# A change to a kernel

A Trainium2 kernel in raw Bass. Each change is traced through the code before it is run; then its result is given, and at the end why.

## The inputs

From the reference program:

~~~python
D_MODEL = 2048
BATCH = 1
SEQ = 256
DEPTH = 1
MIX_WIDTH = D_MODEL
ATTN_WIDTH = MIX_WIDTH // 2
LRU_WIDTH = MIX_WIDTH - ATTN_WIDTH
HEAD_DIM = 64
N_Q_HEADS = ATTN_WIDTH // HEAD_DIM
N_KV_HEADS = 4
Q_PER_KV = N_Q_HEADS // N_KV_HEADS
WINDOW = 128
BLOCK = 128
ROPE_THETA = 10000.0
LRU_BLOCK = 64
N_LRU_BLOCKS = LRU_WIDTH // LRU_BLOCK
CONV_WIDTH = 4
CONV_PAD_LEFT = 2
CONV_PAD_RIGHT = CONV_WIDTH - 1 - CONV_PAD_LEFT
LRU_C = 8.0
PEER_HEADS = 8
PEER_QDIM = 256
PEER_HALF = PEER_QDIM // 2
N_KEYS = 128
N_EXPERTS = N_KEYS * N_KEYS
PEER_TOPK = 16
PEER_CHUNK = 128
EPS = 1e-6
NEG = -1e30
Q_COLS = N_Q_HEADS * HEAD_DIM
KV_COLS = N_KV_HEADS * HEAD_DIM
IN_COLS = Q_COLS + 2 * KV_COLS + 2 * LRU_WIDTH
DEPTH_2 = 2
N_A_LAYERS = DEPTH_2 // 2
N_B_LAYERS = DEPTH_2 - N_A_LAYERS
SSD_EXPAND = 2
SSD_D_INNER = SSD_EXPAND * D_MODEL
SSD_HEAD_DIM = 64
SSD_N_HEADS = SSD_D_INNER // SSD_HEAD_DIM
SSD_N_GROUPS = 8
SSD_HEADS_PER_GROUP = SSD_N_HEADS // SSD_N_GROUPS
def setup_inputs(seed=0):
    out = dict(first_inputs(seed))
    for name, value in second_inputs(seed + 1).items():
        if name != "x":
            out[name + "_2"] = value
    return out
def setup_inputs(seed=0):
    import zlib
    import numpy as np
    out = dict(_drawn_inputs(seed))
    spreads = {}
    factors = {'sink': 8.0,
     'fwd_ba': 8.0,
     'fwd_bx': 8.0,
     'bwd_ba': 8.0,
     'bwd_bx': 8.0,
     'g_attn_out': 4.927,
     'g_lru_out': 5.356,
     'g_ffn': 8.0,
     'ada_b_2': 6.647,
     'ln_g_2': 3.938,
     'ln_b_2': 4.016,
     'a_conv_b_2': 8.0,
     'a_D_2': 8.0,
     'a_norm_g_2': 8.0}
    for name, (base, spread) in spreads.items():
        noise = np.random.default_rng([zlib.crc32(name.encode()), seed]).standard_normal(out[name].shape)
        drawn = base * np.exp(spread * noise) if base else spread * noise
        out[name] = __import__('jax').numpy.asarray(drawn.astype(out[name].dtype))
    for name, factor in factors.items():
        out[name] = (out[name] * factor).astype(out[name].dtype)
    return out
~~~

## The kernel

This version passes the check below. Parts that the changes do not touch are left out, as marked.

~~~python
from contextlib import ExitStack
import numpy as np
import concourse.bass as bass
from concourse import mybir
ALU = mybir.AluOpType
ACT = mybir.ActivationFunctionType
AX = mybir.AxisListType
F32 = mybir.dt.float32
F32R = mybir.dt.float32r
BF16 = mybir.dt.bfloat16
U32 = mybir.dt.uint32
ds = bass.ds
P = 128
S = 256
TT = S // P
D = 2048
KC = D // P
TILE = 1024
# ... lines 19 to 25 left out
LC = LRU // P
PH = 8
# ... lines 28 to 30 left out
EB = NK // QUARTERS
ADA = 512
# ... lines 33 to 35 left out
BC = XC + 2 * SG
DG, DH = 3, 8
# ... lines 38 to 46 left out
PC = Columns()
for _name, _w in [
    ("g_mix", KC), ("g_ffn", KC), ("g_final", KC), ("ln_g", KC), ("ln_b", KC), ("g_attn", LC), ("g_lru", LC),
# ... lines 50 to 56 stand in the diff
for _name, _w in [("ident", P), ("ones", P), ("iota", P), ("iota16", TOPK)]:
# ... lines 58 to 64 left out
STREAM = [
# ... lines 66 to 70 left out
FIRST_BODY = {}
BODIES = 0
for _name, _n in STREAM:
    FIRST_BODY[_name] = BODIES
    BODIES += _n
NB = dict(STREAM)
# ... lines 77 to 90 left out
        self.eng, self.sem, self.n = eng, sem, 0
# ... lines 92 to 95 left out
    def post(self, instruction):
        instruction.then_inc(self.sem, 1)
        self.n += 1
    def wait(self, back=0):
        n = self.n - back
        self.eng.wait_ge(self.sem, n if self.offset is None else self.offset + n)
# ... lines 102 to 111 left out
def build(nc, a, out):
    ctx = ExitStack()
    with ctx:
# ... lines 115 to 119 left out
        def sem(name):
            if name not in names:
                names[name] = ctx.enter_context(nc.semaphore(name))
            return names[name]
        PS = psum("PS", [P, 8, 512])
        X = sb("X", [P, TT, D])
# ... lines 126 to 137 left out
        xt_hi, xt_lo = xt[:, :, 0, :], xt[:, :, 1, :]
        raw = sb("raw", [P, 4, TILE])
        w_hi = sb("w_hi", [P, 4, TILE], F32R)
        w_lo = sb("w_lo", [P, 4, TILE], F32R)
        sc = sb("sc", [P, 4, S], F32, for_sc)
        for_sc.close()
        st_hi = sb("st_hi", [P, 2, S], F32R)
        st_lo = sb("st_lo", [P, 2, S], F32R)
        cc = sb("cc", [P, CC.n])
        pc = sb("pc", [P, PC.n])
        gain = sb("gain", [P, KC])
        diag = sb("diag", [P, TT, P])
        xtmp = sb("xtmp", [P, 2, S])
        second_half = xtmp
# ... lines 152 to 158 stand in the diff
        rr = sb("rr", [P, 2, LC, S], F32, mixer)
# ... lines 160 to 191 left out
        hid0 = sb("hid0", [P, EB, S], F32, peer)
        route = ExitStack()
        pqT = sb("pqT", [P, 2 * PH, S], F32, route)
# ... lines 195 to 205 left out
        route.close()
# ... lines 207 to 212 stand in the diff
        hot2_gate = sb("hot2_gate", [P, 2, 3, 4, EB, 2], BF16, experts)
# ... lines 214 to 221 left out
        row = sb("row", [P, D], F32, final)
# ... lines 223 to 234 left out
        xbc = sb("xbc", [P, BC, S], F32, ssd)
# ... lines 236 to 246 left out
        cbuf = sb("cbuf", [P, 2, S], F32, stepping)
# ... lines 248 to 271 left out
        k2T = sb("k2T", [P, DG * DH, S], F32, dil)
# ... lines 273 to 278 left out
        ada_k = sb("ada_k", [P, 3, ADA], F32, segments)
        ada_acc_k = sb("ada_acc_k", [P, 3, ADA], F32, segments)
# ... lines 281 to 283 left out
        last = ExitStack()
# ... lines 285 to 295 left out
        hi_done, lo_done, tile_used = sem("hi_done"), sem("lo_done"), sem("tile_used")
# ... lines 297 to 299 left out
        xt_turned, xt_hi_done, xt_lo_done = sem("xt_turned"), sem("xt_hi_done"), sem("xt_lo_done")
        act_free, dve_free = sem("act_free"), sem("dve_free")
        ACT_BLOCKS = {"gate": 0, "w_pq": 8, "up0": 24, "up1": 56, "up2": 88, "up3": 120, "z": 152, "k2": 184, "q2": 208}
        DVE_BLOCKS = {"rec": 0, "xbc": 8}
        WIDE = {"w_pq": 0, "xbc": 16, "k2": 64}
        CHUNKS = {"down0": 0, "down1": 64, "down2": 128, "down3": 192, "a_out": 256}
        z_bank = (7, 4)
        SCORES_AT = (3, 5, 7, 9, 10, 12, 13, 14)
# ... lines 308 to 318 stand in the diff
            return (first if s < 2 else second)[:, s % 2, :]
# ... lines 320 to 395 left out
            def low(body, u):
                pool.wait_ge(hi_done, 4 * body + u + 1)
                pool.tensor_tensor(w_lo[:, u, :], raw[:, u, :], w_hi[:, u, :].bitcast(F32), ALU.subtract)\
                    .then_inc(lo_done, 1)
# ... lines 400 to 428 left out
            pool.dma_start(row[:, :], a["rows"][0].partition_broadcast(P)).then_inc(sem("rows_loaded"), 16)
# ... lines 430 to 457 left out
                pool.dma_start(a_rows[:, r, :], a["rows"][1 + r].partition_broadcast(P)).then_inc(sem("rows_loaded"), 16)
            pool.dma_start(cd[:, :], a["cd"]).then_inc(sem("distances_loaded"), 16)
            with pool.Fori(0, 16) as k:
                ada_tiles("kv2", k, ada_k)
# ... lines 462 to 468 left out
        def _(pe):
            def three(o, w_h, w_l, x_h, x_l, start, stop):
                pe.matmul(o, w_h, x_h, start=start, stop=False, skip_group_check=True)
                pe.matmul(o, w_h, x_l, start=False, stop=False, skip_group_check=True)
                return pe.matmul(o, w_l, x_h, start=False, stop=stop, skip_group_check=True)
            def spare_products(n, bank, x=xt_hi[:, KC - 1, :]):
                for _ in range(n):
                    pe.matmul(PS[:, bank, 0:S], x[:, 0:P], x, start=True, stop=True,
                              skip_group_check=True)
            def wide_pair(b, w_h, w_l, k):
                both = xt[:, k, :, :].rearrange("p a s -> p (a s)")
                if k < KC - 1:
                    pe.matmul(PS[:, b, :], w_h, both, start=k == 0, stop=False, skip_group_check=True)
                    return pe.matmul(PS[:, b, 0:S], w_l, xt_hi[:, k, :], start=False, stop=False, skip_group_check=True)
                pe.matmul(PS[:, b, 0:S], w_l, xt_hi[:, k, :], start=False, stop=False, skip_group_check=True)
                return pe.matmul(PS[:, b, :], w_h, both, start=False, stop=True, skip_group_check=True)
            def wide_block(name, j, b):
                for h in range(2):
                    u = 2 * b + h
                    pe.wait_ge(lo_done, 4 * j + (4 * FIRST_BODY[name] + u + 1))
                    for k in range(8):
                        w = slice(k * P, k * P + P)
                        last = wide_pair(b, w_hi[:, u, w], w_lo[:, u, w], 8 * h + k)
                    last.then_inc(tile_used, 1)
            def block_product(name, j, b, o, source=(xt_hi, xt_lo)):
                for h in range(2):
                    u = 2 * b + h
                    pe.wait_ge(lo_done, 4 * j + (4 * FIRST_BODY[name] + u + 1))
                    for k in range(8):
                        w = slice(k * P, k * P + P)
                        last = three(o, w_hi[:, u, w], w_lo[:, u, w],
                                     source[0][:, 8 * h + k, :], source[1][:, 8 * h + k, :],
                                     h == 0 and k == 0, h == 1 and k == 7)
                    last.then_inc(tile_used, 1)
            def channel_blocks(name, free, before):
                with pe.Fori(0, NB[name]) as j:
# ... lines 505 to 543 stand in the diff
                    last = three(PS[0:SHEADS, 2, 0:S], w_dt_hi[:, k, :], w_dt_lo[:, k, :], xt_hi[:, k, :], xt_lo[:, k, :],
                                 k == 0, k == KC - 1)
                last.then_inc(sem("dt_product"), 1)
            def token_columns(tiles, body0, bank0, kpt, after=None, source=(xt_hi, xt_lo)):
                n = 16 // kpt
                for i in range(n):
                    pe.wait_ge(lo_done, tiles + (body0 * 4 + i + 1))
                    for kk in range(kpt):
                        k = i * kpt + kk
                        for tt in range(TT):
                            for g in range(2 // kpt):
# ... lines 555 to 560 left out
                                last = pe.matmul(o, source[0][:, k, t], w_lo[:, u, c:c + 512],
                                                 start=False, stop=k == KC - 1)
# ... lines 563 to 582 stand in the diff
                pe.matmul(PS[:, 7, 0:S], wbd[:, 0, 0, :], wbd[:, 0, 0:2, :].rearrange("p a b -> p (a b)"),
                          start=True, stop=True, skip_group_check=True)
# ... lines 585 to 593 stand in the diff
                pe.wait_ge(dve_free, 2 + DVE_BLOCKS["rec"] + 2 * pair + 2)
# ... lines 595 to 685 left out
            def out_tile(t, rows=range(TT)):
# ... lines 687 to 690 left out
                for tt in rows:
                    for g in range(2):
# ... lines 693 to 698 left out
                        last = pe.matmul(o, y_hi[:, m, t_], w_lo[:, t % 4, c], start=False, stop=m == 15,
# ... lines 700 to 706 stand in the diff
                                     yn[:, tt, c * P:c * P + P], diag[:, tt, :], start=True, stop=True)
                if c % 2:
                    last.then_inc(sem("y_turned"), 1)
            pe.wait_ge(act_free, 2 + ACT_BLOCKS["gate"] + 8)
# ... lines 711 to 721 left out
# ... lines 722 to 731 stand in the diff
                    pe.wait_ge(sem("halves_added"), 2 + WIDE["w_pq"] + 16)
# ... lines 733 to 743 left out
                pe.wait_ge(sem("halves_added"), WIDE["w_pq"] + 16 + b + 1)
# ... lines 745 to 864 left out
# ... lines 865 to 872 stand in the diff
            def turn_steps():
# ... lines 874 to 879 left out
            def turn_group(g):
                bank = 0 if g else 5
# ... lines 882 to 902 left out
            def first_group():
# ... lines 904 to 911 stand in the diff
# ... lines 912 to 990 left out
# ... lines 991 to 998 stand in the diff
                if c >= 4:
                    pe.wait_ge(xt_lo_done, 4 * KC + c - 3)
                for tt in range(TT):
                    last = pe.transpose(PS[:, 4 + c % 4, tt * P:tt * P + P], X[:, tt, c * P:c * P + P], ident)
                last.then_inc(xt_turned, 1)
            for g in range(2 * DG):
                if g >= 2:
                    pe.wait_ge(sem("v2_out"), g - 1)
                def between(i):
# ... lines 1008 to 1106 left out
        def _(act):
            def high(body, u, first=False):
                act.wait_ge(raw_loaded[u], 16 * (body + 1))
# ... lines 1110 to 1120 stand in the diff
                            half_out(name, 2 * j + u // 2, u // 2).then_inc(sem("half_out"), 1)
                            act.sem_inc(act_free, 1)
                        high(j + FIRST_BODY[name] + 1, u)
            def bodies(name, evac=None, start=0, n=None, last=False):
                n = NB[name] if n is None else n
                with act.Fori(start, start + n) as j:
                    for u in range(4):
                        if not last:
                            high(j + FIRST_BODY[name] + 1, u)
# ... lines 1130 to 1153 stand in the diff
            def first_root():
                act.activation(stat[:, 10:11], stat[:, 11:12], ACT.Sqrt)
            act.sem_inc(act_free, 2)
            act.wait_ge(sem("root_operand"), 1)
            first_root()
            for tt in range(TT):
                act.wait_ge(x_loaded[tt], 16)
                act.activation(PS[:, 0:4, :].rearrange("p b n -> p (b n)"), X[:, tt, :], ACT.Square,
                               accum_out=stat[:, tt:tt + 1]).then_inc(sem("x_squared"), 1)
                act.wait_ge(sem("x_squared"), tt + 1)
            act.wait_ge(params_loaded, 16)
            root(stat[:, 2:4], stat[:, 0:2], 1.0 / D, "eps").then_inc(sem("rms_root"), 1)
# ... lines 1166 to 1172 stand in the diff
            act.wait_ge(sem("spl_done"), 1)
# ... lines 1174 to 1220 left out
                                   bias=pc[:, PC["tiny"]:PC["tiny"] + 1]).then_inc(sem("root_done"), 1)
# ... lines 1222 to 1272 left out
            root(stat[:, 2:4], stat[:, 0:2], 1.0 / QC, "eps").then_inc(sem("rms_root"), 1)
# ... lines 1274 to 1296 left out
                    root(rstdb[:, 0, :], PS[:, 7, 0:S], 1.0 / LRU, "eps").then_inc(sem("lru_root"), 1)
# ... lines 1298 to 1302 left out
            high(f + 7, 2)
            half_squares(1, 1)
# ... lines 1305 to 1311 stand in the diff
                one(hid0, i), PS[:, b, 0:S], ACT.Gelu_apprx_tanh).then_inc(act_free, 1)
            for tt in range(TT):
# ... lines 1314 to 1316 left out
                act.activation(hid0[:, tt, :], PS[:, tt, 0:S], ACT.Gelu_apprx_tanh).then_inc(act_free, 1)
# ... lines 1318 to 1388 left out
            root(stat[:, 2:4], stat[:, 0:2], 1.0 / D, "eps").then_inc(sem("rms_root"), 1)
# ... lines 1390 to 1407 stand in the diff
                        silu(2 * j + (u - 2), u - 2)
            def decay_steps(n):
# ... lines 1410 to 1412 left out
                e, row = ex[:, n % 4, :], decay_rows[:, n % 4, :]
# ... lines 1414 to 1416 left out
            def first_decay_steps():
                act.wait_ge(sem("dtn_done"), 1)
                decay_steps(0)
# ... lines 1420 to 1426 stand in the diff
                .then_inc(sem("dt_exp"), 1)
            with act.Fori(1, 8) as j:
# ... lines 1429 to 1490 left out
                        .then_inc(sem("gates_out"), 1)
# ... lines 1492 to 1503 stand in the diff
                act.wait_ge(tile_used, 4 * f + 8 * g + 8)
                if g == 0:
                    act.wait_ge(sem("x4_done"), 1)
                bank = 2 * (g % 2)
# ... lines 1508 to 1570 left out
            root(stat[:, 6:8], moments[:, :, 1], 1.0, "ln_eps").then_inc(sem("ln_root"), 1)
        @block.vector
        def _(dve):
            link = Chain(dve, dve_link)
            def low(body, u):
                dve.wait_ge(hi_done, 4 * body + u + 1)
                dve.tensor_tensor(w_lo[:, u, :], raw[:, u, :], w_hi[:, u, :].bitcast(F32), ALU.subtract)\
                    .then_inc(lo_done, 1)
            def bodies(name, evac=None, start=0, n=None):
                n = NB[name] if n is None else n
                with dve.Fori(start, start + n) as j:
                    if evac:
                        link.loop_from(j, start, evac.links * 2)
                    for u in range(4):
                        low(j + FIRST_BODY[name] + 1, u)
                        if evac and u % 2 == 1:
                            dve.wait_ge(tile_used, 4 * j + (4 * FIRST_BODY[name] + u + 1))
# ... lines 1588 to 1631 stand in the diff
                        dve.wait_ge(xt_hi_done, KC * n + c + 1)
                    dve.tensor_tensor(xt_lo[:, c, :], xtmp[:, c % 2, :], xt_hi[:, c, :].bitcast(F32), ALU.subtract)\
                        .then_inc(xt_lo_done, 1)
            def row_norms(n):
                dve.wait_ge(sem("rms_root"), n)
# ... lines 1637 to 1643 stand in the diff
                    link(dve.reciprocal(t1, t1))
# ... lines 1645 to 1662 left out
            def convolve(o, src, weight, centre, bias=None):
                if bias is None:
                    link(dve.tensor_scalar(o, src, weight(centre), None, ALU.mult))
                else:
                    link(dve.tensor_scalar(o, src, weight(centre), bias, ALU.mult, ALU.add))
                for t in range(4):
                    d = t - centre
                    if d < 0:
                        link(dve.scalar_tensor_tensor(o[:, -d:S], src[:, 0:S + d], weight(t), o[:, -d:S], ALU.mult, ALU.add))
                    if d > 0:
                        link(dve.scalar_tensor_tensor(o[:, 0:S - d], src[:, d:S], weight(t), o[:, 0:S - d], ALU.mult, ALU.add))
            dve.memset(stat[:, 11:12], 1.0).then_inc(sem("root_operand"), 1)
            dve.sem_inc(dve_free, 2)
            dve.sem_inc(sem("halves_added"), 2)
            dve.wait_ge(consts_loaded, 16)
            dve.wait_ge(params_loaded, 16)
            row_norms(1)
# ... lines 1680 to 1686 stand in the diff
            def recurrent(i, b):
                convolve(one(convT, i), PS[:, b, 0:S], lambda t: pc[:, ds(4 * i + (PC["conv_w"] + t), 1)], 2,
                         pc[:, ds(i + PC["conv_b"], 1)])
                dve.sem_inc(dve_free, 1)
# ... lines 1691 to 1825 left out
# ... lines 1826 to 1839 stand in the diff
                link.wait()
# ... lines 1841 to 1843 left out
                link.wait()
# ... lines 1845 to 1928 left out
            def ada_product(stage, k, slot, buffer, acc):
                n = ADA_LOADS[stage, slot]
                dve.wait_ge(sem(f"ada_loaded{slot}"), 16 * k + 16 * (n + 1))
                dve.wait_ge(sem(f"ada_used{slot}"), k + (n + 1))
                dve.scalar_tensor_tensor(acc[:, slot, :], buffer[:, slot, :], silu_c[:, ds(k, 1)], acc[:, slot, :],
                                         ALU.mult, ALU.add).then_inc(sem(f"ada_used{slot}"), 1)
# ... lines 1935 to 2041 left out
                dve.wait_ge(tile_used, 4 * FIRST_BODY["xbc"])
# ... lines 2043 to 2058 left out
            dve.wait_ge(act_free, 2 + ACT_BLOCKS["up3"] + EB)
# ... lines 2060 to 2062 left out
            dve.tensor_tensor(stat[:, 0:2], stat[:, 0:2], stat[:, 14:16], ALU.add).then_inc(sem("sums_added"), 1)
# ... lines 2064 to 2098 stand in the diff
            convolved_body(1)
# ... lines 2100 to 2233 left out
            A_PARTS = ((0, 1024, 0, 2), (1024, 512, 4, 1), (1536, 512, 6, 1))
# ... lines 2235 to 2285 left out
            dve.wait_ge(sem("ln_root"), 1)
# ... lines 2287 to 2306 stand in the diff
                    link(last)
                else:
                    last.then_inc(sem("x4_done"), 1)
            def product_bodies(name, start, end, first_k):
                with dve.Fori(start, end) as j:
                    if name in WIDE:
                        link.loop_from(j, start, 2)
                    for u in range(4):
# ... lines 2315 to 2317 left out
                        if u:
# ... lines 2319 to 2325 stand in the diff
            product_bodies("k2", 6, 12, 0)
# ... lines 2327 to 2329 left out
            def shifted(c):
                dve.wait_ge(xt_turned, 4 * KC + c + 1)
                if c >= 2:
                    dve.wait_ge(xt_lo_done, 4 * KC + c - 1)
                link.post(dve.tensor_scalar(xtmp[:, c % 2, :], PS[:, 4 + c % 4, 0:S], mod[:, 64 + c:65 + c],
                                            mod[:, 48 + c:49 + c], ALU.mult, ALU.add))
# ... lines 2336 to 2520 left out
    pc = np.zeros((P, PC.n), f)
# ... lines 2522 to 2585 left out
~~~

## The check

Each version is built for the chip and then run in the instruction-level simulator with its race detector on. The run must end, and the outputs must be finite and agree with the reference within bounds. A version can fail by a data race, a semaphore race, a deadlock, NaN or inf, wrong values, a read of memory that it has not written, or a refusal by the build. The simulator fills memory that was never written with NaN and refuses most reads of bytes that still belong to an earlier tile.

## Change 1, to the kernel above

~~~diff
--- before.py
+++ after.py
@@ -50,7 +50,7 @@
     ("conv_w", 4 * LC), ("conv_b", LC), ("gate_b", 4 * LC), ("lam", 2 * LC),
     ("ada_b", 96), ("cond", KC), ("a_conv_w", 4 * BC), ("a_conv_b", BC),
     ("norm_g", XC), ("skip", XC), ("dt_bias", 1), ("a_log", 1),
-    ("eps", 1), ("ln_eps", 1), ("tiny", 1), ("rstd3", TT),
+    ("eps", 1), ("ln_eps", 1), ("tiny", 1),
 ]:
     PC.add(_name, _w)
 CC = Columns()
@@ -152,7 +152,6 @@
         stat = sb("stat", [P, 16])
         silu_c = sb("silu_c", [P, KC])
         mod = sb("mod", [P, 96])
-        rstd3 = pc[:, PC["rstd3"]:PC["rstd3"] + TT]
         ident = cc[:, CC["ident"]:CC["ident"] + P]
         ones = cc[:, CC["ones"]:CC["ones"] + P]
         mixer = ExitStack()
@@ -207,6 +206,7 @@
         experts = ExitStack()
         hid1 = sb("hid1", [P, EB, S], F32, experts)
         hid = [hid0, hid1]
+        x_rows = hid0[:, 0:16, :].rearrange("p (t c) s -> p t (c s)", t=TT)
         hot1 = sb("hot1", [P, 2, 4, NK, 2], BF16, experts)
         iota2 = sb("iota2", [P, NK, 2], BF16, experts)
         hot2 = sb("hot2", [P, 2, 4, EB, 2], BF16, experts)
@@ -308,11 +308,16 @@
         TURN_AT = tuple(s + 2 for s in SCORES_AT)
         PROBS_AT = SCORES_AT[:1] + tuple(max(s, t) for s, t in zip(SCORES_AT[1:], TURN_AT))
         VALUES_AT = tuple(t + 1 for t in TURN_AT)
-        PIECE_AT = {0: 0, 1: 1, 4: 2, 8: 3}
+        ROWS_AT = {0: (0, 1), 3: (2,), 6: (3,)}
+        PAIR_BANKS = {"w_pq": (6, 7), "xbc": (5, 6), "k2": (6, 7)}
+        TURN_BANKS = {"w_pq": (0, 1, 2, 3, 4, 5), "xbc": (0, 1, 2, 3, 4, 7), "k2": (0, 1, 2, 3, 4, 5)}
+        TURNS = {"w_pq": 1, "xbc": 2, "k2": 3}
         POOL_BODIES = 12
         GATE_UNITS = [(kind, pair) for kind in (0, 2, 1, 3) for pair in range(LC // 2)]
         dve_link = sem("dve_link")
         block = ctx.enter_context(nc.Block())
+        def turned_at(name, c):
+            return PS[:, TURN_BANKS[name][c % 6], 0:S]
         def one(tensor, i):
             return tensor[:, ds(i, 1), :].rearrange("p a s -> p (a s)")
         def st(first, second, s):
@@ -505,39 +510,68 @@
                     for b in range(2):
                         pe.wait_ge(free, 2 * j + before + b + 1)
                         block_product(name, j, b, PS[:, b, 0:S])
-            def turned_blocks(name, free, before, n, between=()):
-                def product(j, b):
-                    if name in WIDE:
-                        wide_block(name, j, b)
-                    else:
-                        block_product(name, j, b, PS[:, b, 0:S])
+            def first_blocks():
                 for h in range(2):
-                    pe.wait_ge(lo_done, 4 * FIRST_BODY[name] + h + 1)
+                    pe.wait_ge(lo_done, 4 * FIRST_BODY["rec"] + h + 1)
                     for k in range(8):
-                        pe.wait_ge(xt_lo_done, KC * n + max(8 * h + k, 8) + 1)
+                        pe.wait_ge(xt_lo_done, max(8 * h + k, 8) + 1)
                         w = slice(k * P, k * P + P)
-                        if name in WIDE:
-                            last = wide_pair(0, w_hi[:, h, w], w_lo[:, h, w], 8 * h + k)
-                        else:
-                            last = three(PS[:, 0, 0:S], w_hi[:, h, w], w_lo[:, h, w],
-                                         xt_hi[:, 8 * h + k, :], xt_lo[:, 8 * h + k, :],
-                                         h == 0 and k == 0, h == 1 and k == 7)
+                        last = three(PS[:, 0, 0:S], w_hi[:, h, w], w_lo[:, h, w],
+                                     xt_hi[:, 8 * h + k, :], xt_lo[:, 8 * h + k, :],
+                                     h == 0 and k == 0, h == 1 and k == 7)
                     last.then_inc(tile_used, 1)
-                pe.wait_ge(free, before + 2)
-                product(0, 1)
-                start = 1
+                pe.wait_ge(dve_free, DVE_BLOCKS["rec"] + 2)
+                block_product("rec", 0, 1, PS[:, 1, 0:S])
+                with pe.Fori(1, NB["rec"]) as j:
+                    for b in range(2):
+                        pe.wait_ge(dve_free, 2 * j + DVE_BLOCKS["rec"] + b + 1)
+                        block_product("rec", j, b, PS[:, b, 0:S])
+            def turned_pair(name, rows):
+                n = TURNS[name]
+                def turn_chunk(c):
+                    if c % 4 == 0:
+                        pe.wait_ge(sem("rows_scaled"), 4 * n + c // 4 - 3)
+                        pe.wait_ge(sem("rows_scaled_too"), 4 * n + c // 4 - 3)
+                    if c >= 6:
+                        pe.wait_ge(xt_lo_done, KC * n + c - 5)
+                    for tt in range(TT):
+                        last = pe.transpose(turned_at(name, c)[:, tt * P:tt * P + P], rows[:, tt, c * P:c * P + P], ident)
+                    last.then_inc(xt_turned, 1)
+                def chunk_products(c):
+                    h = c // 8
+                    if c % 8 == 0:
+                        pe.wait_ge(lo_done, 4 * FIRST_BODY[name] + h + 3)
+                    pe.wait_ge(xt_lo_done, KC * n + c + 1)
+                    w = slice(c % 8 * P, c % 8 * P + P)
+                    for b in range(2):
+                        u = 2 * b + h
+                        last = wide_pair(PAIR_BANKS[name][b], w_hi[:, u, w], w_lo[:, u, w], c)
+                        if b == 0 and c % 8 == 7:
+                            last.then_inc(tile_used, 1)
+                    if c == KC - 1:
+                        last.then_inc(tile_used, 2)
+                for c in range(6):
+                    turn_chunk(c)
+                for c in range(KC):
+                    chunk_products(c)
+                    if c + 6 < KC:
+                        turn_chunk(c + 6)
+            def wide_blocks(name, free, before, between=()):
+                for b in range(2):
+                    wide_block(name, 1, b)
+                start = 2
                 for end, work in between:
                     if end > start:
                         with pe.Fori(start, end) as j:
                             for b in range(2):
                                 pe.wait_ge(free, 2 * j + before + b + 1)
-                                product(j, b)
+                                wide_block(name, j, b)
                     work()
-                    start = end
+                    start = max(start, end)
                 with pe.Fori(start, NB[name]) as j:
                     for b in range(2):
                         pe.wait_ge(free, 2 * j + before + b + 1)
-                        product(j, b)
+                        wide_block(name, j, b)
             def step_product():
                 pe.wait_ge(sem("w_dt_split"), 2)
                 for k in range(KC):
@@ -563,20 +597,13 @@
                     last.then_inc(tile_used, 1)
                     if after:
                         after(i)
-            def turn(n, by=None):
+            def first_turn():
                 for c in range(KC):
                     if c >= 8:
-                        pe.wait_ge(xt_lo_done, KC * n + c - 7)
-                    if n == 3 and c % 4 == 0:
-                        spare_products(8 if c else 28, c % 8, st_hi[:, 0, :])
-                        pe.wait_ge(sem("x_normed"), c // 4 + 1)
-                        pe.wait_ge(sem("x_normed_too"), c // 4 + 1)
+                        pe.wait_ge(xt_lo_done, c - 7)
                     for tt in range(TT):
-                        o, x = PS[:, c % 8, tt * P:tt * P + P], X[:, tt, c * P:c * P + P]
-                        if by:
-                            last = pe.matmul(o, x, by(tt), start=True, stop=True)
-                        else:
-                            last = pe.transpose(o, x, ident)
+                        last = pe.matmul(PS[:, c % 8, tt * P:tt * P + P], X[:, tt, c * P:c * P + P], diag[:, tt, :],
+                                         start=True, stop=True)
                     last.then_inc(xt_turned, 1)
             pe.wait_ge(sem("bd_zero"), 1)
             for _ in range(9):
@@ -585,9 +612,9 @@
             pe.wait_ge(consts_loaded, 16)
             for tt in range(TT):
                 pe.wait_ge(x_loaded[tt], 16)
-            pe.wait_ge(sem("diag_done"), 1)
-            turn(0, lambda tt: diag[:, tt, :])
-            turned_blocks("rec", dve_free, DVE_BLOCKS["rec"], 0)
+            pe.wait_ge(sem("rstd_done"), 1)
+            first_turn()
+            first_blocks()
             pe.wait_ge(sem("bd_loaded"), 128)
             def gate_unit(n):
                 kind, pair = GATE_UNITS[n]
@@ -700,7 +727,7 @@
                                          skip_group_check=True)
                 return last
             spare_products(22, 7)
-            pe.wait_ge(sem("diag_done"), 2)
+            pe.wait_ge(sem("rstd_done"), 2)
             for c in range(LC):
                 for tt in range(TT):
                     last = pe.matmul(PS[:, 4 + c // 2, (c % 2) * S + tt * P:(c % 2) * S + tt * P + P],
@@ -722,10 +749,9 @@
             pe.wait_ge(sem("x_half"), 3)
             spare_products(28, 4)
             pe.wait_ge(sem("x1_done"), 1)
-            pe.wait_ge(sem("diag_done"), 3)
-            turn(1, lambda tt: diag[:, tt, :])
+            turned_pair("w_pq", x_rows)
             pe.wait_ge(act_free, 2 + ACT_BLOCKS["w_pq"])
-            turned_blocks("w_pq", sem("halves_added"), WIDE["w_pq"], 1)
+            wide_blocks("w_pq", sem("halves_added"), WIDE["w_pq"])
             pe.wait_ge(sem("keys_loaded"), 16)
             def score_keys(tt):
                 if tt == 0:
@@ -865,8 +891,7 @@
             down_stage(3, 0, False, 3)
             pe.wait_ge(sem("x_half"), 7)
             spare_products(28, 4)
-            pe.wait_ge(sem("diag_done"), 4)
-            turn(2, lambda tt: diag[:, tt, :])
+            turned_pair("xbc", X)
             def step_and_modulation():
                 step_product()
                 ada_sum("down3", 3, acc_down)
@@ -904,8 +929,8 @@
                 pe.wait_ge(sem("conv_read"), 2 + XC + SG + 1)
                 turn_group(0)
                 cb_group(0)
-            turned_blocks("xbc", dve_free, DVE_BLOCKS["xbc"], 2,
-                          ((1, step_and_modulation), (6, turn_steps), (22, first_group)))
+            step_and_modulation()
+            wide_blocks("xbc", dve_free, DVE_BLOCKS["xbc"], ((6, turn_steps), (22, first_group)))
             pe.wait_ge(sem("mod_done"), 7)
             def y_pair(b):
                 g = b // 4
@@ -991,8 +1016,9 @@
             norm_tile(63, (0,)).then_inc(sem("first_rows"), 1)
             norm_tile(62, (1,)).then_inc(tile_used, 1)
             norm_tile(63, (1,)).then_inc(tile_used, 1)
-            turn(3)
-            turned_blocks("k2", sem("halves_added"), WIDE["k2"], 3)
+            spare_products(28, 7, st_hi[:, 0, :])
+            turned_pair("k2", X)
+            wide_blocks("k2", sem("halves_added"), WIDE["k2"])
             ada_sum("a_out", 3, ada_acc_a)
             pe.wait_ge(sem("halves_added"), 2 + WIDE["k2"] + 24)
             def turn_shifted(c):
@@ -1110,11 +1136,17 @@
                 if not first:
                     act.wait_ge(tile_used, 4 * body + u - 3)
                 act.activation(w_hi[:, u, :], raw[:, u, :], ACT.Copy).then_inc(hi_done, 1)
-            def half_out(name, i, b):
+            def half_out(name, i, b, bank=None):
                 act.wait_ge(sem("halves_added"), i + (WIDE[name] + 1))
-                return act.activation(second_half[:, b, :], PS[:, b, S:2 * S], ACT.Copy)
+                return act.activation(second_half[:, b, :], PS[:, b if bank is None else bank, S:2 * S], ACT.Copy)
             def wide_bodies(name):
-                with act.Fori(0, NB[name]) as j:
+                for b in range(2):
+                    act.wait_ge(tile_used, 4 * FIRST_BODY[name] + 2 * b + 2)
+                    half_out(name, b, b, PAIR_BANKS[name][b]).then_inc(sem("half_out"), 1)
+                    act.sem_inc(act_free, 1)
+                    high(FIRST_BODY[name] + 1, b + 1)
+                high(FIRST_BODY[name] + 1, 3)
+                with act.Fori(1, NB[name]) as j:
                     for u in range(4):
                         if u % 2 == 1:
                             act.wait_ge(tile_used, 4 * (j + FIRST_BODY[name]) + u + 1)
@@ -1130,24 +1162,31 @@
                         if evac and u % 2 == 1:
                             act.wait_ge(tile_used, 4 * (j + FIRST_BODY[name]) + u + 1)
                             evac(2 * j + u // 2, u // 2)
-            def turned(n, scale, bias=None, ahead=None):
+            def first_turned(ahead):
                 for c in range(KC):
-                    if ahead:
-                        ahead(c)
-                    act.wait_ge(xt_turned, KC * n + c + 1)
-                    act.activation(xt_hi[:, c, :], PS[:, c % 8, 0:S], ACT.Identity, scale=scale(c),
-                                   bias=bias(c) if bias else 0.0).then_inc(xt_hi_done, 1)
-            def balanced(n, scale, bias, ahead=None):
+                    ahead(c)
+                    act.wait_ge(xt_turned, c + 1)
+                    act.activation(xt_hi[:, c, :], PS[:, c % 8, 0:S], ACT.Identity,
+                                   scale=pc[:, PC["g_mix"] + c:PC["g_mix"] + c + 1]).then_inc(xt_hi_done, 1)
+            def scaled_rows(name, rows, c):
+                for piece in ROWS_AT.get(c, ()):
+                    columns = slice(piece * 512, piece * 512 + 512)
+                    act.activation(rows[:, 0, columns], X[:, 0, columns], ACT.Copy, scale=stat[:, 12:13])\
+                        .then_inc(sem("rows_scaled"), 1)
+            def high_ahead(name, c):
+                if c == 14:
+                    high(FIRST_BODY[name] + 1, 0)
+            def balanced(name, scale, bias, ahead):
+                n = TURNS[name]
                 for c in range(KC):
-                    if ahead:
-                        ahead(c)
+                    ahead(c)
                     act.wait_ge(xt_turned, KC * n + c + 1)
                     if c % 2:
                         if c > 1:
                             act.wait_ge(xt_lo_done, KC * n + c - 1)
-                        act.activation(xtmp[:, 1, :], PS[:, c % 8, 0:S], ACT.Identity, scale=scale[:, c:c + 1],
+                        act.activation(xtmp[:, 1, :], turned_at(name, c), ACT.Identity, scale=scale[:, c:c + 1],
                                        bias=bias[:, c:c + 1]).then_inc(sem("xt_full"), 1)
-                    act.activation(xt_hi[:, c, :], PS[:, c % 8, 0:S], ACT.Identity, scale=scale[:, c:c + 1],
+                    act.activation(xt_hi[:, c, :], turned_at(name, c), ACT.Identity, scale=scale[:, c:c + 1],
                                    bias=bias[:, c:c + 1]).then_inc(xt_hi_done, 1)
             def root(o, i, scale, eps):
                 return act.activation(o, i, ACT.Sqrt, scale=scale, bias=pc[:, PC[eps]:PC[eps] + 1])
@@ -1166,7 +1205,7 @@
             def first_high(c):
                 if c % 4 == 2:
                     high(0, c // 4, first=True)
-            turned(0, lambda c: pc[:, PC["g_mix"] + c:PC["g_mix"] + c + 1], ahead=first_high)
+            first_turned(first_high)
             act.wait_ge(sem("lam_ready"), 1)
             act.activation(spl[:, 1, :], spl[:, 1, :], ACT.Exp).then_inc(sem("lam_exp"), 1)
             bodies("rec")
@@ -1305,7 +1344,13 @@
             act.wait_ge(sem("sums_added"), 1)
             root(stat[:, 2:4], stat[:, 0:2], 1.0 / D, "eps").then_inc(sem("rms_root"), 1)
             high(f + 7, 3)
-            turned(1, lambda c: pc[:, PC["g_ffn"] + c:PC["g_ffn"] + c + 1])
+            act.wait_ge(sem("rstd_done"), 3)
+            for c in range(KC):
+                scaled_rows("w_pq", x_rows, c)
+                high_ahead("w_pq", c)
+                act.wait_ge(xt_turned, KC + c + 1)
+                act.activation(xt_hi[:, c, :], turned_at("w_pq", c), ACT.Identity,
+                               scale=pc[:, PC["g_ffn"] + c:PC["g_ffn"] + c + 1]).then_inc(xt_hi_done, 1)
             wide_bodies("w_pq")
             act.activation(silu_c[:, :], pc[:, PC["cond"]:PC["cond"] + KC], ACT.Silu).then_inc(sem("silu_c_done"), 1)
             first_gelu = lambda i, b: act.activation(
@@ -1390,18 +1435,23 @@
             high(FIRST_BODY["xbc"], 3)
             act.wait_ge(sem("mod_done"), 6)
             act.wait_ge(sem("gain_done"), 1)
-            balanced(2, gain, mod[:, 0:KC])
+            act.wait_ge(sem("rstd_done"), 4)
+            def final_rows(c):
+                scaled_rows("xbc", X, c)
+                high_ahead("xbc", c)
+            balanced("xbc", gain, mod[:, 0:KC], final_rows)
             act.sem_inc(sem("conv_read"), 2)
             def silu(i, b):
                 act.wait_ge(sem("conv_done"), i + 1)
                 act.activation(one(xbc, i), cbuf[:, b, :], ACT.Silu,
                                bias=pc[:, ds(i + PC["a_conv_b"], 1)]).then_inc(sem("conv_read"), 1)
-            def convolved_body(j, ahead=None):
+            def convolved_body(j, ahead=None, banks=(0, 1)):
                 for u in range(4):
                     if u % 2 == 1:
                         act.wait_ge(tile_used, 4 * j + (4 * FIRST_BODY["xbc"] + u + 1))
-                        half_out("xbc", 2 * j + u // 2, u // 2).then_inc(sem("half_out"), 1)
-                    high(j + (FIRST_BODY["xbc"] + 1), u)
+                        half_out("xbc", 2 * j + u // 2, u // 2, banks[u // 2]).then_inc(sem("half_out"), 1)
+                    if banks == (0, 1) or u:
+                        high(j + (FIRST_BODY["xbc"] + 1), u)
                     if ahead and u == 3:
                         ahead()
                     if u >= 2:
@@ -1420,7 +1470,7 @@
                 decay_steps(1)
             act.wait_ge(sem("w_dt_loaded"), 32)
             act.activation(w_dt_hi[:, :, :], w_dt[:, :, :], ACT.Copy).then_inc(sem("w_dt_high"), 1)
-            convolved_body(0)
+            convolved_body(0, banks=PAIR_BANKS["xbc"])
             act.wait_ge(sem("dt_abs"), 1)
             act.activation(dtp[:, 0, :], dtt[:, 0, :], ACT.Exp).then_inc(sem("dt_exp"), 1)
             act.activation(stat[0:SHEADS, 12:13], pc[0:SHEADS, PC["a_log"]:PC["a_log"] + 1], ACT.Exp)\
@@ -1492,12 +1542,13 @@
             act.wait_ge(sem("ln_moments"), 1)
             root(stat[:, 6:8], a_moments[:, :, 1], 1.0, "ln_eps").then_inc(sem("ln_root"), 1)
             act.wait_ge(sem("ln_scale"), 1)
-            def normed_columns(c):
-                if c in PIECE_AT:
-                    columns = slice(PIECE_AT[c] * 512, PIECE_AT[c] * 512 + 512)
+            def normed_rows(c):
+                for piece in ROWS_AT.get(c, ()):
+                    columns = slice(piece * 512, piece * 512 + 512)
                     act.activation(X[:, 0, columns], X[:, 0, columns], ACT.Identity, scale=stat[:, 8:9], bias=stat[:, 2:3])\
-                        .then_inc(sem("x_normed"), 1)
-            balanced(3, pc[:, PC["ln_g"]:PC["ln_g"] + KC], pc[:, PC["ln_b"]:PC["ln_b"] + KC], normed_columns)
+                        .then_inc(sem("rows_scaled"), 1)
+                high_ahead("k2", c)
+            balanced("k2", pc[:, PC["ln_g"]:PC["ln_g"] + KC], pc[:, PC["ln_b"]:PC["ln_b"] + KC], normed_rows)
             wide_bodies("k2")
             f = FIRST_BODY["v2"]
             def values_out(g):
@@ -1588,44 +1639,33 @@
                             evac(2 * j + u // 2, u // 2)
                 if evac:
                     link.end(n)
-            def halves_added(name, o, i, b):
+            def halves_added(name, o, i, b, bank=None):
                 dve.wait_ge(sem("half_out"), i + (WIDE[name] + 1))
-                link(dve.tensor_tensor(o, PS[:, b, 0:S], second_half[:, b, :], ALU.add))
+                link(dve.tensor_tensor(o, PS[:, b if bank is None else bank, 0:S], second_half[:, b, :], ALU.add))
                 dve.sem_inc(sem("halves_added"), 1)
             def banks(first, n):
                 return PS[:, first:first + n, :].rearrange("p b n -> p (b n)")
-            def turned(n, scale, bias=None, ahead=None):
-                if not bias:
-                    for c in range(KC):
-                        if ahead:
-                            ahead(c)
-                        dve.wait_ge(xt_hi_done, KC * n + c + 1)
-                        dve.scalar_tensor_tensor(xt_lo[:, c, :], PS[:, c % 8, 0:S], scale(c),
-                                                 xt_hi[:, c, :].bitcast(F32), ALU.mult, ALU.subtract)\
-                            .then_inc(xt_lo_done, 1)
-                    return
-                def shifted(c):
-                    dve.wait_ge(xt_hi_done, KC * n + c + 1)
-                    if c >= 2:
-                        dve.wait_ge(xt_lo_done, KC * n + c - 1)
-                    link.post(dve.tensor_scalar(xtmp[:, c % 2, :], PS[:, c % 8, 0:S], scale(c), bias(c),
-                                                ALU.mult, ALU.add))
-                shifted(0)
+            def first_turned(ahead):
                 for c in range(KC):
-                    if c + 1 < KC:
-                        shifted(c + 1)
-                    link.wait(1 if c + 1 < KC else 0)
-                    dve.tensor_tensor(xt_lo[:, c, :], xtmp[:, c % 2, :], xt_hi[:, c, :].bitcast(F32), ALU.subtract)\
+                    ahead(c)
+                    dve.wait_ge(xt_hi_done, c + 1)
+                    dve.scalar_tensor_tensor(xt_lo[:, c, :], PS[:, c % 8, 0:S], pc[:, PC["g_mix"] + c:PC["g_mix"] + c + 1],
+                                             xt_hi[:, c, :].bitcast(F32), ALU.mult, ALU.subtract)\
                         .then_inc(xt_lo_done, 1)
-            def balanced(n, scale, bias, ahead=None):
+            def scaled_rows(name, rows, c):
+                for piece in ROWS_AT.get(c, ()):
+                    columns = slice(piece * 512, piece * 512 + 512)
+                    dve.tensor_scalar(rows[:, 1, columns], X[:, 1, columns], stat[:, 13:14], None, ALU.mult)\
+                        .then_inc(sem("rows_scaled_too"), 1)
+            def balanced(name, scale, bias, ahead):
+                n = TURNS[name]
                 for c in range(KC):
-                    if ahead:
-                        ahead(c)
+                    ahead(c)
                     if c % 2 == 0:
                         dve.wait_ge(xt_hi_done, KC * n + c + 1)
                         if c:
                             dve.wait_ge(xt_lo_done, KC * n + c - 1)
-                        link(dve.tensor_scalar(xtmp[:, 0, :], PS[:, c % 8, 0:S], scale[:, c:c + 1], bias[:, c:c + 1],
+                        link(dve.tensor_scalar(xtmp[:, 0, :], turned_at(name, c), scale[:, c:c + 1], bias[:, c:c + 1],
                                                ALU.mult, ALU.add))
                     else:
                         dve.wait_ge(sem("xt_full"), 8 * (n - 2) + c // 2 + 1)
@@ -1637,7 +1677,11 @@
                 link(dve.reciprocal(stat[:, 12:14], stat[:, 2:4]))
                 for tt in range(TT):
                     last = dve.tensor_scalar(diag[:, tt, :], ident, stat[:, 12 + tt:13 + tt], None, ALU.mult)
-                last.then_inc(sem("diag_done"), 1)
+                last.then_inc(sem("rstd_done"), 1)
+            def row_scales(n):
+                dve.wait_ge(sem("rms_root"), n + 2)
+                dve.reciprocal(stat[:, 12:14], stat[:, 2:4]).then_inc(sem("rstd_done"), 1)
+                dve.wait_ge(sem("rstd_done"), n + 2)
             def softplus_parts(o, x, e, t1, t2, t3, twin=None):
                 def first():
                     link(dve.tensor_scalar(t1, e, 2.0, None, ALU.add))
@@ -1680,7 +1724,7 @@
             def first_low(c):
                 if c % 4 == 3:
                     low(0, c // 4)
-            turned(0, lambda c: pc[:, PC["g_mix"] + c:PC["g_mix"] + c + 1], ahead=first_low)
+            first_turned(first_low)
             lam = pc[:, PC["lam"]:PC["lam"] + 2 * LC]
             link(dve.tensor_scalar(spl[:, 0, :], lam, -1.0, None, ALU.mult))
             dve.scalar_tensor_tensor(spl[:, 1, :], lam, -1.0, lam, ALU.mult, ALU.min).then_inc(sem("lam_ready"), 1)
@@ -1826,14 +1870,23 @@
             dve.sem_inc(sem("x1_done"), 1)
             dve.wait_ge(sem("x_squared"), 6)
             dve.tensor_tensor(stat[:, 0:2], stat[:, 0:2], stat[:, 14:16], ALU.add).then_inc(sem("sums_added"), 1)
-            row_norms(3)
-            def last_low(c):
-                if c == 8:
+            row_scales(1)
+            for c in range(KC):
+                scaled_rows("w_pq", x_rows, c)
+                if c == 5:
                     low(f + 7, 3)
-            turned(1, lambda c: pc[:, PC["g_ffn"] + c:PC["g_ffn"] + c + 1], ahead=last_low)
+                if c == 15:
+                    low(f + 8, 0)
+                dve.wait_ge(xt_hi_done, KC + c + 1)
+                dve.scalar_tensor_tensor(xt_lo[:, c, :], turned_at("w_pq", c), pc[:, PC["g_ffn"] + c:PC["g_ffn"] + c + 1],
+                                         xt_hi[:, c, :].bitcast(F32), ALU.mult, ALU.subtract).then_inc(xt_lo_done, 1)
+            for b in range(2):
+                halves_added("w_pq", pqT[:, b, :], b, b, PAIR_BANKS["w_pq"][b])
+                low(f + 8, b + 1)
+            low(f + 8, 3)
             queries = lambda i, b: halves_added("w_pq", one(pqT, i), i, b)
             queries.links = 1
-            bodies("w_pq", queries)
+            bodies("w_pq", queries, 1, NB["w_pq"] - 1)
             def best(values, left, o_values, o_indices, n):
                 for i in range(n):
                     link.post(dve.max(o_values(i)[:, 0:8], values(i)))
@@ -2064,35 +2117,37 @@
             dve.wait_ge(sem("mod_done"), 6)
             dve.tensor_tensor(gain[:, :], mod[:, 16:32], pc[:, PC["g_final"]:PC["g_final"] + KC], ALU.mult)\
                 .then_inc(sem("gain_done"), 1)
-            row_norms(4)
-            link(dve.tensor_copy(rstd3, stat[:, 12:14]))
+            row_scales(2)
             dve.wait_ge(sem("gain_done"), 1)
             def last_down_work(c):
-                if c == 8:
+                scaled_rows("xbc", X, c)
+                if c == 5:
                     low(FIRST_BODY["xbc"], 3)
                 if c in (10, 12):
                     ada_product("down3", 15, c // 2 - 4, ada, acc_down)
-            balanced(2, gain, mod[:, 0:KC], last_down_work)
+            balanced("xbc", gain, mod[:, 0:KC], last_down_work)
             dve.wait_ge(sem("w_dt_high"), 1)
             for half in range(2):
                 k = slice(half * 8, half * 8 + 8)
                 dve.tensor_tensor(w_dt_lo[:, k, :], w_dt[:, k, :], w_dt_hi[:, k, :].bitcast(F32), ALU.subtract)\
                     .then_inc(sem("w_dt_split"), 1)
-            def convolved_body(j):
+            def convolved_body(j, banks=(0, 1)):
                 for b in range(2):
                     i = 2 * j + b
                     dve.wait_ge(tile_used, 4 * j + (4 * FIRST_BODY["xbc"] + 2 * b + 2))
                     dve.wait_ge(sem("conv_read"), i + 1)
-                    halves_added("xbc", PS[:, b, 0:S], i, b)
-                    convolve(cbuf[:, b, :], PS[:, b, 0:S], lambda t: pc[:, ds(4 * i + (PC["a_conv_w"] + t), 1)], 3)
+                    halves_added("xbc", PS[:, banks[b], 0:S], i, b, banks[b])
+                    convolve(cbuf[:, b, :], PS[:, banks[b], 0:S], lambda t: pc[:, ds(4 * i + (PC["a_conv_w"] + t), 1)], 3)
                     dve.sem_inc(dve_free, 1)
                     dve.sem_inc(sem("conv_done"), 1)
             def rows_scaled(tt):
                 dve.wait_ge(sem("rows_loaded"), 16)
-                dve.scalar_tensor_tensor(X[:, tt, :], X[:, tt, :], rstd3[:, tt:tt + 1],
-                                         row[:, :], ALU.mult, ALU.mult).then_inc(sem("x3_done"), 1)
+                dve.wait_ge(sem("rows_scaled"), 8)
+                dve.wait_ge(sem("rows_scaled_too"), 8)
+                dve.wait_ge(xt_turned, 3 * KC)
+                dve.tensor_tensor(X[:, tt, :], X[:, tt, :], row[:, :], ALU.mult).then_inc(sem("x3_done"), 1)
             hp = slice(0, SHEADS)
-            convolved_body(0)
+            convolved_body(0, PAIR_BANKS["xbc"])
             dve.wait_ge(sem("dt_product"), 1)
             link(dve.tensor_scalar(dtt[:, 1, :], PS[hp, 2, 0:S], pc[hp, PC["dt_bias"]:PC["dt_bias"] + 1], None, ALU.add))
             dve.scalar_tensor_tensor(dtt[:, 0, :], dtt[:, 1, :], -1.0, dtt[:, 1, :], ALU.mult, ALU.min).then_inc(sem("dt_abs"), 1)
@@ -2287,20 +2342,22 @@
             link(dve.reciprocal(stat[:, 8:10], stat[:, 6:8]))
             dve.scalar_tensor_tensor(stat[:, 2:4], a_moments[:, :, 0], -1.0, stat[:, 8:10], ALU.mult, ALU.mult)\
                 .then_inc(sem("ln_scale"), 1)
-            def normed_columns(c):
-                if c in PIECE_AT:
-                    columns = slice(PIECE_AT[c] * 512, PIECE_AT[c] * 512 + 512)
+            def normed_rows(c):
+                for piece in ROWS_AT.get(c, ()):
+                    columns = slice(piece * 512, piece * 512 + 512)
                     dve.tensor_scalar(X[:, 1, columns], X[:, 1, columns], stat[:, 9:10], stat[:, 3:4], ALU.mult, ALU.add)\
-                        .then_inc(sem("x_normed_too"), 1)
+                        .then_inc(sem("rows_scaled_too"), 1)
+                if c in (0, 5):
+                    low(f + 16, 3 if c else 2)
+                if c == 15:
+                    low(f + 17, 0)
             dve.wait_ge(sem("ln_scale"), 1)
-            balanced(3, pc[:, PC["ln_g"]:PC["ln_g"] + KC], pc[:, PC["ln_b"]:PC["ln_b"] + KC], normed_columns)
-            low(f + 16, 2)
-            low(f + 16, 3)
+            balanced("k2", pc[:, PC["ln_g"]:PC["ln_g"] + KC], pc[:, PC["ln_b"]:PC["ln_b"] + KC], normed_rows)
             link(dve.memset(ada_acc_k[:, :, :], 0.0))
             def rows_applied(tt):
                 dve.wait_ge(sem("rows_loaded"), 48)
-                dve.wait_ge(sem("x_normed"), 4)
-                dve.wait_ge(sem("x_normed_too"), 4)
+                dve.wait_ge(sem("rows_scaled"), 12)
+                dve.wait_ge(sem("rows_scaled_too"), 12)
                 link(dve.tensor_tensor(X[:, tt, :], X[:, tt, :], a_rows[:, 0, :], ALU.mult))
                 last = dve.tensor_tensor(X[:, tt, :], X[:, tt, :], a_rows[:, 1, :], ALU.add)
                 if tt == 0:
@@ -2319,7 +2376,13 @@
                             ada_product("kv2", j + first_k, u - 1, ada_k, ada_acc_k)
                 if name in WIDE:
                     link.end(end - start)
-            product_bodies("k2", 0, 3, 0)
+            for b in range(2):
+                halves_added("k2", k2T[:, b, :], b, b, PAIR_BANKS["k2"][b])
+                low(FIRST_BODY["k2"] + 1, b + 1)
+                ada_product("kv2", 0, b, ada_k, ada_acc_k)
+            low(FIRST_BODY["k2"] + 1, 3)
+            ada_product("kv2", 0, 2, ada_k, ada_acc_k)
+            product_bodies("k2", 1, 3, 0)
             rows_applied(0)
             product_bodies("k2", 3, 6, 0)
             rows_applied(1)
~~~

### Trace

1. The diff, hunk by hunk.
 - `pc` loses `rstd3`, and the alias `rstd3` goes.
 - `x_rows` is a new view of `hid0[:, 0:16, :]`, 16*256 = 4096 fp32, as [P, 2, 2048].
 - New tables: `ROWS_AT`, `PAIR_BANKS`, `TURN_BANKS`, `TURNS`, `turned_at`.
 - PE: `turned_blocks` and `turn` become `first_blocks`, `first_turn`, `turned_pair` and `wide_blocks`. `diag_done` becomes `rstd_done`.
 - ACT: `half_out` takes a bank, `wide_bodies` peels body 0, and `scaled_rows`, `high_ahead` and `balanced(name…)` appear.
 - DVE: `halves_added` takes a bank; `scaled_rows`, `row_scales` and peeled bodies appear; `rows_scaled(tt)` multiplies by `row` only.
 - Semaphores `rows_scaled` and `rows_scaled_too` replace `x_normed*`.

2. Row semaphore counts. `ROWS_AT` gives pieces 0,1 at c=0, 2 at c=3 and 3 at c=6, so 4 posts per phase and engine. The PE wait is `4*n + c//4 - 3`. For n=1, c=0 it is 1; for n=2 it is 5; for n=3, c=12 it is 12. These match totals of 4, 8 and 12.

3. Can the start of a turn deadlock? PE turns chunks 0..5 first.
 - Chunks 4,5 need piece 1, posted by both engines at c=0.
 - After `chunk_products(0)` PE turns chunk 6, needing `xt_lo_done` KC*n+1. Chunk 8 (after products 2) needs piece 2, posted at c=3 before the engines wait for chunk 3, which is turned already.
 - Chunk 12 (after products 6) needs piece 3, posted at c=6 before the wait on chunk 6, which PE turns after products 0.
 
 No cycle here.

4. Weight tiles and `lo_done` order. PE at c=0 waits `4*FB+3`, so units 0..2 must be split; at c=8 it waits for unit 3.
 - w_pq: ACT issues `high(f + 7, 3)` before its loop. DVE issues `low(f + 7, 3)` at c=5. PE at c=0 needs units 0..2, whose lows lie in lines left out; the old `last_low` split only unit 3 in the loop, so three were already done. Products 0..5 do not need unit 3.
 - xbc: ACT has `high(FIRST_BODY["xbc"], 3)`, and DVE does unit 3 at c=5. Same shape.
 - k2: the old code did `low(f + 16, 2)` and then `low(f + 16, 3)` after the turn. The new code has `if c in (0, 5): low(f + 16, 3 if c else 2)`: c=0 gives unit 2, c=5 gives unit 3. The highs of units 2 and 3 precede the ACT loop in omitted lines, or the old `balanced(3…)` would have lacked them before `wide_bodies`, which only raises body +1. This holds.

5. `tile_used` order. In `chunk_products`, b=0,c=7 increments by 1 (unit 0) and b=0,c=15 by 1 (unit 1); then `last.then_inc(tile_used, 2)` applies at c=KC-1 to the b=1 matmul. The total is 4.
 - Unit 2's use at c=7 is not posted until the end, which is conservative.
 - `high_ahead` at c=14 runs `high(FB+1, 0)`, waiting `tile_used >= 4*(FB+1)+0-3 = 4FB+1`. PE posts that at products 7, needing `xt_lo_done` of chunk 7. Met.
 - The wait needs unit 0 of body FB only. Fine.
 - DVE `low(FB+1,0)` at c=15 waits `hi_done` 4(FB+1)+1, and ACT did that high at c=14. `w_lo[:,0]` was read by PE through c=7. The wait chain from high (`tile_used`) through `hi_done` covers it.

6. At c=15, two increments could land on one instruction. For b=0, `c % 8 == 7` posts 1 on the b=0 matmul; b=1 posts 2 on its own matmul. Each instruction has one increment. An increment of 2 on a compute instruction: the Trainium skill says compute semaphores increment by 1, DMA by 16. Would 2 be refused? `sem_inc(act_free, 2)` is a sequencer operation, so it proves nothing for an engine instruction. Another skill statement describes an increment as a completion update without a strict ban on 2. This remains a small doubt.

7. Peeled ACT body, `wide_bodies`.
 - b=0 waits `4FB+2`. `tile_used` reaches 4FB+2 when the b=0 bank finishes at c=15, and the b=1 matmul may still be running in bank 7. ACT reads bank 6 for b=0 `half_out`; PE writes bank 7. Different banks, no collision.
 - b=1 waits 4FB+4, after everything.
 - `high(FB+1, 1)` waits 4FB+2; `high(FB+1,2)` waits 4FB+3; unit 3 waits 4FB+4. All right.

8. `half_out` for i=0 waits `halves_added >= WIDE+1`. The semaphore starts at 2, so the value is WIDE+2 at i=0, and i=1 needs WIDE+2. `second_half` is `xtmp`. In `balanced`, the `xtmp[:,0]` read by DVE for the last even chunk, c=14, must precede ACT's `half_out` writing `xtmp[:,0]`. PE's c=15 products wait `xt_lo_done` KC*n+16, covering DVE's reads, and ACT waits on that PE post. Closed.

9. PSUM banks in the pair. For xbc, turn banks are 0,1,2,3,4,7 and pair banks 5,6. Chunk c=6 reuses bank 0 after `xt_lo_done` KC*n+1, i.e. chunk 0 consumed by DVE. On odd chunks DVE does not read PSUM; it waits `xt_full`, and ACT's two reads happen first. Does `xt_lo_done` for odd c cover ACT's `xt_hi` read? The tensor_tensor needs `xt_hi`, and the ACT order is xtmp then xt_hi; the previous version relied on the same wait at distance 8 for the same bank reuse. ACT and DVE may both read one bank: on an even chunk DVE waits `xt_hi_done`, on an odd one only ACT reads. Fine.

10. After the pair, the wide body 1 writes banks 0 and 1 through `wide_block(name, 1, b)` with no wait on `free`. Banks 0/1 last held turned chunks: with c%6, bank 0 holds 0,6,12 and bank 1 holds 1,7,13. PE has waited `xt_lo_done` KC*n+16, so both are read out. `wide_block` for xbc follows `step_and_modulation`, whose products use bank 2, holding chunk 2,8,14, also consumed. `ada_sum` banks are left out.
 - Body 2 waits `2*j+before+b+1` = before+5 at b=0, with the counter starting at 2: three blocks (0,1,2) evacuated. Bank 0 at j=2 needs block 2. Correct.
 - For xbc, blocks in banks 5/6 are convolved by DVE; `turn_group` uses bank 5 or 0 at `turn_steps` after body 6. By then `dve_free` is far past. Fine.
 - `pe.wait_ge(act_free, 2 + ACT_BLOCKS["w_pq"])` stands after the w_pq pair, and the pair itself wrote banks 0..7 before it. The old `turn(1)` also wrote banks 0..7 before this wait, and the pair follows `x1_done`, `x_half`.

11. `spare_products(28, 4)` before w_pq and xbc write bank 4, then turns overwrite bank 4 on the same engine. For k2, `spare_products(28, 7, …)` writes bank 7, which the pair then opens with start at k=0, b=1. In `wide_pair` start is on 512 columns. Is the earlier user of bank 7 read out? Old code had spare products into bank c%8=0 and 4 only, and chunk 7 turned into bank 7 after x_normed, which follows the LN. In the new code the spares write bank 7 right after the `norm_tile` calls, without waiting for anything.
 - `norm_tile`/`out_tile` output rows 0 and 1 land in some banks. `token_columns`-like layouts use `bank0 + …`; in `out_tile` the `o` line is left out, with `for tt in rows: for g in range(2)`. X has 2048 columns, so 2 tt × 4 groups × 512 = 8 banks hold a full a_out product, though tiles of 1024 columns give g in 2 per tile and the parts are evacuated.
 - `A_PARTS = ((0, 1024, 0, 2), (1024, 512, 4, 1), (1536, 512, 6, 1))` gives bank starts 0, 4 and 6 for columns. With two rows of tiles, column group 3 of row 1 would plausibly be in bank 7 when tt=1.
 - The final call before the spares is `norm_tile(63, (1,)).then_inc(tile_used, 1)`: tile 63's last row product. Its accumulator is read by DVE only after that increment.
 
 Which bank does it hold? The third field may be a bank start with a per-tt layout: columns 0..1023 from bank 0 with 2 banks, then row stride unknown. If bank = 4*tt + g, starts 4 and 6 would not be column starts. With 2 banks per 1024 columns per row, part one covers banks 0,1 (row 0) and 2,3 (row 1); part two at bank 4 covers 4 (row 0) and 5 (row 1); part three at 6 covers 6 (row 0) and 7 (row 1). That reads `(col, width, bank, banks_per_row)` and uses all eight banks exactly. Alternatively row 1's banks are offset 2: columns 1024+ of tile type 2: tt*2+g+4, giving 4,5 row 0 and 6,7 row 1. Either way row 1 of the second half ends in bank 7.

12. So does the `spare_products` call destroy live sums? The default `start=True, stop=True` overwrites `PS[:, 7, 0:S]`, columns 0..255, of the row 1 result for columns 1536..2047. DVE evacuates after `tile_used`, and no PE wait stands between `norm_tile(63, (1,))` and `spare_products(28, 7, …)`. The old version's spares at bank 0 (c=0) came likewise without a wait: `spare_products(8 if c else 28, c % 8, st_hi…)` preceded the `x_normed` wait. Bank 0 holds columns 0..1023, finished earlier by tiles 60, 61 or so, and may have been read by then. Bank 7 is in the last tile computed. The exact `norm_tile` line is left out, so the placement rests on `A_PARTS` and the eight-bank count.

13. Row scaling in place for xbc: X is scaled, then `rows_scaled(tt)` waits 8, 8 and `xt_turned` 3*KC = 48, which is n=2 complete. Good. For w_pq, `x_rows` uses `hid0` before the first gelu at up0; `route` regions are beside it. It is PE-read before `up0`. Whether `hid0` shares bytes with mixer buffers such as `rr` still in use is covered before the row scaling by ACT's wait on `rstd_done` and DVE's waits on `tile_used`, `x_half` and `x_squared`, which follow the mixer work. `stat[:,12:14]` is rewritten after earlier use. `rms_root` waits are n+2 = 3, 4. Matches `row_norms(3)`, `(4)`.

14. Ranking. The bank 7 spares come first: a PE write to a bank whose last result DVE reads after `tile_used`, with nothing between, so unordered accesses on one bank. The race detector would report it before values are compared. Smaller doubts are the increment of 2 and the omitted bank layouts. The forecast is a data race on PSUM bank 7 at the start of the k2 turn.

Verdict before the run: it fails with a data race (chance of passing: 35 in 100).

### Result

The version failed with a data race.

~~~text
PsumBankConflict: PSUM bank conflict (core 0): DVE READ(PS) and the earlier PE WRITE(PS) both use PSUM bank 7, partitions 0-31, and nothing orders them: the earlier instruction is PE instruction #16878 and engine DVE is only synchronized with PE instructions through #16859.
Prior Instruction I-10741 :  PE Matmult out=[dt.float32@PS_set+3584:[[4096, 128], [1, 256]]] in=[dt.float32r@st_hi_set:[[512, 128], [1, 256]], dt.float32r@st_hi_set:[[512, 128], [1, 128]]] start_tensor_calc=True stop_tensor_calc=True tile_size=(128, 128) tile_position=(0, 0) 
Current Instruction I-22879 : DVE TensorTensor wait:S[tile_used]>=856 out=[dt.float32@a_product_set+1024:[[2048, 128], [1, 512]]] in=[dt.float32@PS_set+3584:[[4096, 128], [1, 512]], dt.float32@a_gate_set+1536:[[2048, 128], [1, 512]]] op=AluOpType.mult  update:S[dve_link]++1
~~~

## Trying a fix

Steps 11, 12 and 14 found this: `3584` is `7 * 512`, bank 7; the unordered PE write is a spare product from `st_hi`, and DVE's reading multiply waits only `tile_used` >= 856. The spares need an already-read bank; bank 0 took the old turn's first 28 here.

~~~diff
--- before.py
+++ after.py
@@ -1017,5 +1017,5 @@
             norm_tile(62, (1,)).then_inc(tile_used, 1)
             norm_tile(63, (1,)).then_inc(tile_used, 1)
-            spare_products(28, 7, st_hi[:, 0, :])
+            spare_products(28, 0, st_hi[:, 0, :])
             turned_pair("k2", X)
             wide_blocks("k2", sem("halves_added"), WIDE["k2"])
~~~

Bank 0 received 28 spare products at this same point in the version that passed, so its earlier readers are already ordered. Chunk 0 is later transposed over them on the same engine, after the `rows_scaled` waits, and bank 7 is first written after those waits. No count or space changes. The remaining risk is a hidden fault in the k2 pair or its peeled body, whose semaphore counts agree on paper. Chance of passing: 83 in 100.

The patched version passed the check.

The simulator run shows no conflict on bank 0 and no second fault; the patched version was not run on a chip. The patch cures the fault: the fillers leave the unread sums alone. It adds no wait and gives up only the new filler bank. That bank 0's readers are "already ordered" rests on passing runs, since the ordering lines are left out.

## Why change 1 failed

The rule is the message's: two engines that use one PSUM bank in the same 32-partition quadrant need an order between them. In the kernel before the change, the layer-norm waits on `x_normed` and `x_normed_too` stood between these sums and the turn's first write to their bank, at chunk 7.

A chip could be harmed too: a filler that runs before the DVE read overwrites needed sums, and by the Trainium skill's PSUM page a TensorE write and a VectorE read in one bank and quadrant at the same time raise `PSUM_COLLISION`, and the read mostly gets wrong data (not run).

The trace in hindsight. The forecast before the run was right, by the real cause. Steps 11 and 12 decided it.

Step 10 is false in "`turn_group` uses bank 5 or 0 at `turn_steps` after body 6". The entry `(6, turn_steps)` runs after body 5, and the printed call `turn_group(0)` stands with `first_group`, after body 21.

The bank placement in step 11 was inferred from `A_PARTS`, since the output line is left out; the message confirms that DVE still has a result to read in bank 7. Step 12 is false in "Bank 0 holds columns 0..1023": a bank holds 512 fp32 values in a partition. That it was "finished earlier by tiles 60, 61 or so" was a guess. Step 4's earlier highs and lows also rest on left-out lines.

Step 6's doubt about `then_inc(tile_used, 2)` is settled for build and simulator, as the patched version keeps it and passes; the chip is not run.

To carry over. When filler matmuls are moved to another PSUM bank, find the last result held there and check that the first filler is ordered after its last read, by a wait on the reader or on work that follows it. The producer's own increment does not protect it.
